# Reordering the mixer's step schedule and reassigning PSUM banks for the gate and Fourier-branch products

A Trainium2 kernel in raw Bass, reviewed for correctness before it was run.

## The reference

~~~python
import jax, jax.numpy as jnp
from jax import lax
import numpy as np
D_MODEL = 1024
BATCH = 1
SEQ = 512
DEPTH = 1
N_HEADS = 8
N_KV = 2
GQ = N_HEADS // N_KV
HD = 64
Q_WIDTH = N_HEADS * HD
KV_WIDTH = N_KV * HD
WINDOW = 128
BLK = 128
N_FGROUPS = 4
FG_DIM = 128
F_WIDTH = N_FGROUPS * FG_DIM
N_BUCKETS = 32
MAX_DIST = 128
D_FF = 2816
EPS = 1e-6
NEG = -1e30
IN_WIDTH = Q_WIDTH + 2 * KV_WIDTH + F_WIDTH + 2 * D_MODEL
kernel_name = "hybrid_window_gqa_fnet_gated_macaron"
def _rms(x, g):
    xf = x.astype(jnp.float32)
    y = xf * lax.rsqrt(jnp.mean(xf * xf, axis=-1, keepdims=True) + EPS)
    return (y * g.astype(jnp.float32)).astype(x.dtype)
def _swiglu(h, w_up, w_down):
    gate, up = jnp.split(h @ w_up, 2, axis=-1)
    return (jax.nn.silu(gate) * up) @ w_down
def _t5_bucket_and_rel():
    rel = (np.arange(3 * BLK)[None, :] - BLK) - np.arange(BLK)[:, None]
    half = N_BUCKETS // 2
    max_exact = half // 2
    ret = (rel > 0).astype(np.int32) * half
    n = np.abs(rel)
    n_safe = np.maximum(n, 1).astype(np.float32)
    large = max_exact + (np.log(n_safe / max_exact) / np.log(MAX_DIST / max_exact)
                         * (half - max_exact)).astype(np.int32)
    large = np.minimum(large, half - 1)
    bucket = ret + np.where(n < max_exact, n, large)
    return rel, bucket.astype(np.int32)
def _window_attention(q, k, v, sink, rel_bias):
    B, S = q.shape[0], q.shape[1]
    nb = S // BLK
    qb = q.reshape(B, nb, BLK, N_KV, GQ, HD).astype(jnp.float32)
    pad = ((0, 0), (BLK, BLK), (0, 0))
    kp = jnp.pad(k, pad).reshape(B, nb + 2, BLK, N_KV, HD)
    vp = jnp.pad(v, pad).reshape(B, nb + 2, BLK, N_KV, HD)
    def win(t):
        return jnp.concatenate([t[:, :-2], t[:, 1:-1], t[:, 2:]], axis=2).astype(jnp.float32)
    kw, vw = win(kp), win(vp)
    s = jnp.einsum('bnqkgd,bnjkd->bnkgqj', qb, kw) * (HD ** -0.5)
    rel, bucket = _t5_bucket_and_rel()
    bias = rel_bias.astype(jnp.float32)[bucket]
    bias = jnp.transpose(bias, (2, 0, 1)).reshape(N_KV, GQ, BLK, 3 * BLK)
    key_idx = np.arange(nb)[:, None] * BLK - BLK + np.arange(3 * BLK)[None, :]
    mask = (np.abs(rel) <= WINDOW)[None] & ((key_idx >= 0) & (key_idx < S))[:, None, :]
    mask = jnp.asarray(mask)[None, :, None, None]
    s = jnp.where(mask, s + bias, NEG)
    sk = sink.astype(jnp.float32).reshape(1, 1, N_KV, GQ, 1, 1)
    m = jnp.maximum(s.max(axis=-1, keepdims=True), sk)
    p = jnp.exp(s - m)
    w = p / (p.sum(axis=-1, keepdims=True) + jnp.exp(sk - m))
    o = jnp.einsum('bnkgqj,bnjkd->bnqkgd', w, vw)
    return o.reshape(B, S, Q_WIDTH).astype(q.dtype)
def _fourier_mix(f):
    B, S = f.shape[0], f.shape[1]
    fg = f.astype(jnp.float32).reshape(B, S, N_FGROUPS, FG_DIM)
    y = jnp.fft.fft2(fg, axes=(1, 3), norm="ortho").real
    return y.reshape(B, S, F_WIDTH).astype(f.dtype)
def setup_inputs(seed: int = 0) -> dict:
    key = jax.random.key(seed)
    ks = jax.random.split(key, 20)
    f32 = jnp.float32
    def w(k, shape, fan_in):
        return jax.random.normal(k, shape, f32) * (fan_in ** -0.5)
    def gain(k, shape):
        return 1.0 + 0.02 * jax.random.normal(k, shape, f32)
    return {
        "x": jax.random.normal(ks[0], (BATCH, SEQ, D_MODEL), f32),
        "g_ffn1": gain(ks[1], (DEPTH, D_MODEL)),
        "w_up1": w(ks[2], (DEPTH, D_MODEL, 2 * D_FF), D_MODEL),
        "w_down1": w(ks[3], (DEPTH, D_FF, D_MODEL), D_FF),
        "g_mix": gain(ks[4], (DEPTH, D_MODEL)),
        "w_in": w(ks[5], (DEPTH, D_MODEL, IN_WIDTH), D_MODEL),
        "b_gate": 0.01 * jax.random.normal(ks[6], (DEPTH, 2 * D_MODEL), f32),
        "sink": 0.5 * jax.random.normal(ks[7], (DEPTH, N_HEADS), f32),
        "rel_bias": 0.5 * jax.random.normal(ks[8], (N_BUCKETS, N_HEADS), f32),
        "w_branch_a": w(ks[9], (DEPTH, Q_WIDTH, D_MODEL), Q_WIDTH),
        "w_branch_b": w(ks[10], (DEPTH, F_WIDTH, D_MODEL), F_WIDTH),
        "w_out": w(ks[11], (DEPTH, D_MODEL, D_MODEL), D_MODEL),
        "g_ffn2": gain(ks[12], (DEPTH, D_MODEL)),
        "w_up2": w(ks[13], (DEPTH, D_MODEL, 2 * D_FF), D_MODEL),
        "w_down2": w(ks[14], (DEPTH, D_FF, D_MODEL), D_FF),
        "g_final": gain(ks[15], (D_MODEL,)),
    }
def reference(x, g_ffn1, w_up1, w_down1, g_mix, w_in, b_gate, sink, rel_bias,
              w_branch_a, w_branch_b, w_out, g_ffn2, w_up2, w_down2, g_final):
    o_q = Q_WIDTH
    o_k = o_q + KV_WIDTH
    o_v = o_k + KV_WIDTH
    o_f = o_v + F_WIDTH
    for l in range(DEPTH):
        x = x + 0.5 * _swiglu(_rms(x, g_ffn1[l]), w_up1[l], w_down1[l])
        h = _rms(x, g_mix[l])
        z = h @ w_in[l]
        q, k, v = z[..., :o_q], z[..., o_q:o_k], z[..., o_k:o_v]
        f = z[..., o_v:o_f]
        gates = jax.nn.sigmoid(z[..., o_f:] + b_gate[l])
        gate_a, gate_b = gates[..., :D_MODEL], gates[..., D_MODEL:]
        y_a = _window_attention(q, k, v, sink[l], rel_bias) @ w_branch_a[l]
        y_b = _fourier_mix(f) @ w_branch_b[l]
        x = x + (gate_a * y_a + gate_b * y_b) @ w_out[l]
        x = x + 0.5 * _swiglu(_rms(x, g_ffn2[l]), w_up2[l], w_down2[l])
    return _rms(x, g_final)
_drawn_inputs = setup_inputs
def setup_inputs(seed=0):
    import zlib
    import numpy as np
    out = dict(_drawn_inputs(seed))
    spreads = {}
    factors = {'g_ffn1': 6.11,
     'g_mix': 7.208,
     'b_gate': 64.0,
     'sink': 8.0,
     'g_ffn2': 7.717,
     'g_final': 8.168}
    for name, (base, spread) in spreads.items():
        noise = np.random.default_rng([zlib.crc32(name.encode()), seed]).standard_normal(out[name].shape)
        drawn = base * np.exp(spread * noise) if base else spread * noise
        out[name] = __import__('jax').numpy.asarray(drawn.astype(out[name].dtype))
    for name, factor in factors.items():
        out[name] = (out[name] * factor).astype(out[name].dtype)
    return out
~~~

## The kernel before

This version passed the check below.

Parts that the change does not touch are left out, as marked.

~~~python
from contextlib import ExitStack
import numpy as np
import concourse.bass as bass
from concourse import mybir
F32 = mybir.dt.float32
F32R = mybir.dt.float32r
ACT = mybir.ActivationFunctionType
ALU = mybir.AluOpType
P = 128
SEQ, D_MODEL, D_FF = 512, 1024, 2816
N_HEADS, N_KV, HD = 8, 2, 64
GQ = N_HEADS // N_KV
BLK = WINDOW = 128
N_BUCKETS, MAX_DIST = 32, 128
N_FGROUPS, FG_DIM = 4, 128
Q_WIDTH, KV_WIDTH, F_WIDTH = N_HEADS * HD, N_KV * HD, N_FGROUPS * FG_DIM
EPS, NEG = 1e-6, -1e30
DK = D_MODEL // P
FK = D_FF // P
TB = SEQ // P
SLOTS = 4
BANKS = 4
DOWN_TILES = [list(range(14, 20)), list(range(2, 8)), list(range(8, 14)), [20, 21, 0, 1]]
DOWN_PARTS = [len(tiles) for tiles in DOWN_TILES]
assert sorted(sum(DOWN_TILES, [])) == list(range(FK)) and len(DOWN_PARTS) == SLOTS
DIRECT = 6
PAIRS = FK - DIRECT
assert DIRECT % 2 == 0 and PAIRS % 2 == 0
UP_GRANULES = 2 * DIRECT + SLOTS * PAIRS
G_UP = [0, None]
G_DOWN = [UP_GRANULES, None]
G_F = G_DOWN[0] + SLOTS * DK
G_K = G_F + N_FGROUPS
G_V, G_Q = G_K + 1, G_K + 2
G_B = G_Q + GQ
G_A = G_B + 2 * DK
G_OUT = G_A + 2 * DK
G_UP[1] = G_OUT + DK
G_DOWN[1] = G_UP[1] + UP_GRANULES
G_WIN = [g + 2 * DIRECT for g in G_UP]
G_END = G_DOWN[1] + SLOTS * DK
O_UP = [0, None]
O_DOWN = [2 * DIRECT, None]
O_F = O_DOWN[0] + DK
O_K = O_F + N_FGROUPS
O_V, O_Q = O_K + 1, O_K + 2
O_B = O_Q + GQ
O_A = O_B + 2 * DK
O_OUT = O_A + 2 * DK
O_UP[1] = O_OUT + DK
O_DOWN[1] = O_UP[1] + 2 * DIRECT
NORM_FFN1, NORM_MIX, NORM_FFN2, NORM_FINAL = range(4)
B_SUM, B_RSTD = 4, 5
B_CH, B_POS = 4, 6
B_S = 4
B_PT, B_O = [2, 6], 3
B_B = [1, 0, 7]
HALF = SEQ // 2
T_B11, T_2, T_B21, T_4, T_1, T_3, T_B22, T_B12 = range(8)
T_HI_ORDER = [T_B11, T_1, T_B21, T_2, T_4, T_3, T_B22]
T_LO_ORDER = [T_B11, T_2, T_B21, T_4, T_1, T_3, T_B22]
HK = DK // 2
G0, G1, G2, G3 = range(4)
W_X, W_Y = [4, 5], [6, 7]
CONV = [7, 8, 9, 1, 2, 3, 4, 5, 6, 0, 10]
NPOS = SEQ // 2 + 2
CH_AT = TB * 2 * NPOS
TABLE = CH_AT + 2 * FG_DIM
X_BANKS = 6
X_ORDER = [("h", 0), ("w", 0), ("h", 1), ("h", 2), ("x", 0), ("h", 3), ("h", 4), ("x", 1), ("h", 5),
           ("h", 6), ("s", 0), ("h", 7), ("x", 2), ("w", 1), ("x", 3), ("x", 4), ("s", 1), ("s", 2),
           ("s", 3), ("x", 5), ("x", 6), ("x", 7), ("w", 2), ("s", 4), ("s", 5), ("s", 6), ("s", 7),
           ("w", 3)]
NREL = 2 * WINDOW + 1
ROWS = 4 * DK + 2 * DK
def t5_buckets():
    rel = np.arange(-WINDOW, WINDOW + 1)
    half = N_BUCKETS // 2
    max_exact = half // 2
    n = np.abs(rel)
    n_safe = np.maximum(n, 1).astype(np.float32)
    large = max_exact + (np.log(n_safe / max_exact) / np.log(MAX_DIST / max_exact)
                         * (half - max_exact)).astype(np.int32)
    large = np.minimum(large, half - 1)
    return (rel > 0).astype(np.int32) * half + np.where(n < max_exact, n, large)
def shape_constants():
    s, k = np.arange(SEQ)[:, None], np.arange(NPOS)[None, :]
    turn = 2 * np.pi * ((s * k) % SEQ) / SEQ
    scale = 1.0 / np.sqrt(SEQ * FG_DIM)
    pos = np.concatenate([np.cos(turn) * scale, -np.sin(turn) * scale], axis=1)
    pos = pos.reshape(TB, P, 2 * NPOS).transpose(1, 0, 2).reshape(P, CH_AT)
    c = np.arange(FG_DIM)
    turn = 2 * np.pi * ((c[:, None] * c[None, :]) % FG_DIM) / FG_DIM
    tables = np.concatenate([pos, np.cos(turn), np.sin(turn)], axis=1).astype(np.float32)
    onehot = np.zeros((N_BUCKETS, NREL + 1), np.float32)
    onehot[t5_buckets(), NREL - 1 - np.arange(NREL)] = 1.0
    return {"tables": tables, "onehot": onehot}
def window(nb):
    blocks = [TB - 1 - j for j in (nb + 1, nb, nb - 1) if 0 <= j < TB]
    return blocks, blocks[0] - (TB - 2 - nb)
MIXER = """
    f 0; f 1; f 2; f 3; channels 0; k; v; positions 0; channels 1; q 0; positions 1; channels 2; q 1;
    positions 2; channels 3; q 2; turn_v; positions 3; q 3;
    scores 0 0; scores 0 1; gate_b 0 0 0; gate_b 0 0 1; scores 0 2; scores 0 3; max 0; gate_b 0 0 2; exp 0;
    scores 1 0; normalize 0; gate_b 0 0 3; gate_b 0 1 0; scores 1 1; turn 0 0; turn 0 1; scores 1 2;
    gate_b 0 1 1; values 0 0; scores 1 3; max 1; values 0 1; exp 1; normalize 1; gate_b 0 1 2; gate_b 0 1 3;
    branch_b 0 0 0; sigmoid 0;
    scores 2 0; scores 2 1; turn 1 0; branch_b 0 0 1; turn 1 1; branch_b 0 1 0; values 1 0; values 1 1;
    scores 2 2; scores 2 3; max 2; take_b 0 0; exp 2; normalize 2; branch_b 0 1 1; gate_b 1 0 0; gate_b 1 0 1;
    take_b 0 1; gate_b 1 0 2; gate_b 1 0 3; turn 2 0; turn 2 1;
    scores 3 0; scores 3 1; gate_b 1 1 0; values 2 0; turn 2 2; values 2 1; scores 3 2; scores 3 3; max 3;
    exp 3; normalize 3; gate_b 1 1 1; gate_b 1 1 2; gate_b 1 1 3; values 2 2; sigmoid 1;
    scores 4 0; branch_b 1 0 0; turn 3 0; turn 3 1; scores 4 1; branch_b 1 0 1; values 3 0; turn 3 2;
    values 3 1; scores 4 2; scores 4 3; max 4; exp 4; take_b 1 0; branch_b 1 1 0; normalize 4; values 3 2;
    branch_b 1 1 1; gate_b 2 0 0;
    scores 5 0; scores 5 1; take_b 1 1; gate_b 2 0 1; turn 4 0; turn 4 1; gate_b 2 0 2; gate_b 2 0 3;
    values 4 0; values 4 1; turn 4 2; scores 5 2; scores 5 3; max 5; exp 5; normalize 5; gate_b 2 1 0;
    values 4 2; gate_b 2 1 1; gate_b 2 1 2; gate_b 2 1 3; branch_b 2 0 0; turn 5 0; turn 5 1;
    scores 6 0; scores 6 1; values 5 0; turn 5 2; values 5 1; scores 6 2; scores 6 3; max 6; exp 6;
    branch_b 2 0 1; values 5 2; normalize 6; branch_b 2 1 0; branch_b 2 1 1; sigmoid 2; take_b 2 0; take_b 2 1;
    gate_b 3 0 0; gate_b 3 0 1; turn 6 0;
    scores 7 0; turn 6 1; gate_b 3 0 2; scores 7 1; values 6 0; scores 7 2; scores 7 3; values 6 1; max 7;
    exp 7; normalize 7; gate_b 3 0 3; gate_b 3 1 0; gate_b 3 1 1; gate_b 3 1 2; gate_b 3 1 3; turn 7 0;
    turn 7 1; branch_b 3 0 0; branch_b 3 0 1; values 7 0; branch_b 3 1 0; values 7 1; branch_b 3 1 1;
    sigmoid 3; take_b 3 0; take_b 3 1;
"""
def mixer_schedule():
    words = [step.split() for step in MIXER.replace("\n", " ").split(";") if step.strip()]
    return [(kind, *map(int, numbers)) for kind, *numbers in words]
def granule_tiles(g):
    for down in G_DOWN:
        if down <= g < down + SLOTS * DK:
            return DOWN_PARTS[(g - down) % SLOTS]
    if G_B <= g < G_A and (g - G_B) % SLOTS >= 2 or G_A <= g < G_OUT and (g - G_A) % 2:
        return GQ
    return DK
def landed(g):
    return 16 * (g // SLOTS + 1 - PAIRS * sum(g >= down for down in G_DOWN))
def window_count(q, group):
    if group == G3:
        return SLOTS * (q + 1) - (q == PAIRS - 1)
    if group == G0:
        return SLOTS * q - 1 if q else 0
    return SLOTS * q + group
def turn_index(u, b):
    return sum(len(window(v // N_KV)[0]) for v in range(u)) + b
def build(nc, io):
    x, out = io["x"], io["out"]
    w_up = [io["w_up1"][0].rearrange("(k p) n -> p k n", p=P), io["w_up2"][0].rearrange("(k p) n -> p k n", p=P)]
    w_down = [io["w_down1"][0].rearrange("(k p) n -> p k n", p=P), io["w_down2"][0].rearrange("(k p) n -> p k n", p=P)]
    w_in = io["w_in"][0].rearrange("(k p) n -> p k n", p=P)
    w_a = io["w_branch_a"][0]
    w_b = io["w_branch_b"][0].rearrange("(k p) n -> p k n", p=P)
    w_out = io["w_out"][0].rearrange("(k p) n -> p k n", p=P)
    bias_rows = nc.dram_tensor("bias_rows", [N_HEADS, SEQ], F32, kind="Internal").ap()
    steps = mixer_schedule()
    with ExitStack() as ctx:
        base = 16512
        at = [base]
        TILE_AT = SEQ * 4
        def place(name, shape, dt, offset=None):
            here = at[0] if offset is None else offset
            size = int(np.prod(shape[1:])) * 4
            t = nc.alloc_sbuf_tensor_at(name, shape, dt, offset=here)
            if offset is None:
                at[0] = here + (size + 31) // 32 * 32
            return t, here, (size + 31) // 32 * 32
        even_t, _, _ = place("even_t", [P, NPOS], F32)
        consts, _, _ = place("consts", [P, ROWS], F32)
        warm, _, _ = place("warm", [P, 2], F32)
        sink, _, _ = place("sink", [P, N_HEADS], F32)
        half, _, _ = place("half", [P, TB], F32)
        var, _, _ = place("var", [P, TB], F32)
        rinv, _, _ = place("rinv", [P, TB], F32)
        mx, _, _ = place("mx", [P, 2, GQ], F32)
        negm, _, _ = place("negm", [P, 2, GQ], F32)
        sdiff, _, _ = place("sdiff", [P, 2, GQ], F32)
        psumr, _, _ = place("psumr", [P, 2, GQ], F32)
        esink, _, _ = place("esink", [P, 2, GQ], F32)
        den, _, _ = place("den", [P, 2, GQ], F32)
        rden, _, _ = place("rden", [P, 2, GQ], F32)
        at[0] = (at[0] + TILE_AT - 1) // TILE_AT * TILE_AT
        xT, _, _ = place("xT", [P, DK * SEQ], F32)
        h_hi, h_at, _ = place("h_hi", [P, DK * SEQ], F32R)
        h_lo, _, _ = place("h_lo", [P, DK * SEQ], F32R)
        t_sum, _, _ = place("t_sum", [P, 8, HK, HALF], F32, h_at)
        t_lo, _, _ = place("t_lo", [P, 7, HK, HALF], F32R, h_at)
        raw, _, _ = place("raw", [P, SLOTS, DK, P], F32)
        w_hi, _, _ = place("w_hi", [P, SLOTS, DK, P], F32R)
        w_lo, _, _ = place("w_lo", [P, SLOTS, DK, P], F32R)
        rstd, _, _ = place("rstd", [P, SEQ], F32)
        ssum, ssum_at, _ = place("ssum", [P, SEQ], F32)
        sq, _, _ = place("sq", [P, 2, SEQ], F32)
        p1_t, _, p1_size = place("p1_t", [P, 2, HALF], F32, ssum_at)
        u2_t, _, u2_size = place("u2_t", [P, 2, HALF], F32, ssum_at + p1_size)
        u3_t, _, _ = place("u3_t", [P, HALF], F32, ssum_at + p1_size + u2_size)
        ga_t, _, _ = place("ga_t", [P, SEQ], F32)
        gb_t, _, _ = place("gb_t", [P, SEQ], F32)
        ua_t, ua_at, _ = place("ua_t", [P, SEQ], F32)
        ub_t, _, _ = place("ub_t", [P, SEQ], F32)
        bias_row, br_at, _ = place("bias_row", [N_HEADS, SEQ], F32)
        assert br_at + SEQ * 4 == ua_at + 3 * SEQ * 4
        gate_t, up_t = [ga_t, gb_t], [ua_t, ub_t]
        s_a, _, _ = place("s_a", [P, GQ, 3 * BLK], F32, ssum_at)
        s_b, _, _ = place("s_b", [P, GQ, 3 * BLK], F32, ua_at)
        s_t = [s_a, s_b]
        y_t, _, _ = place("y_t", [P, SEQ], F32)
        rows = y_t
        ident, _, _ = place("ident", [P, P], F32)
        ones, _, _ = place("ones", [P, P], F32)
        assert at[0] % (TILE_AT // 2) == 0
        a_hi, act_at, a_size = place("a_hi", [P, FK * SEQ], F32R)
        a_lo, al_at, _ = place("a_lo", [P, FK * SEQ], F32R)
        a_t, _, _ = place("a_t", [P, FK * SEQ], F32, al_at)
        hf_at = al_at + (FK - 2 * DK) * SEQ * 4
        assert FK - 2 * DK >= DIRECT
        hf_hi, _, _ = place("hf_hi", [P, DK * SEQ], F32R, hf_at)
        hf_lo, _, _ = place("hf_lo", [P, DK * SEQ], F32R, hf_at + DK * SEQ * 4)
        t_hi, _, t_size = place("t_hi", [P, 7, HK, HALF], F32R, act_at)
        raw_b, _, raw_size = place("raw_b", [P, SLOTS, DK, P], F32, act_at + t_size)
        assert t_size + raw_size <= a_size
        pair_raw = [raw_b, raw]
        assert at[0] <= nc.sbuf_usable_end, (at[0], nc.sbuf_usable_end)
        act_end = at[0]
        x_rows, _, xr_size = place("x_rows", [P, TB, D_MODEL], F32, act_at)
        gain_rows, gr_at, gr_size = place("gain_rows", [DK, P], F32, h_at)
        table_b, tb_at, tb_size = place("table_b", [N_BUCKETS, N_HEADS], F32, gr_at + gr_size)
        onehot, _, _ = place("onehot", [N_BUCKETS, NREL + 1], F32, tb_at + tb_size)
        here = [act_at]
        def reuse(name, shape, dt):
# ... lines 231 to 256 left out
        banks = [ctx.enter_context(nc.psum_tensor(f"bank{i}", [P, SEQ], F32)) for i in range(8)]
        def sem(name):
            return ctx.enter_context(nc.semaphore(name))
# ... lines 260 to 431 left out
        def _(act):
# ... lines 433 to 615 left out
            for r in range(2):
# ... lines 617 to 631 left out
                for step in steps:
# ... lines 633 to 654 left out
                    elif kind == "q":
# ... lines 656 to 660 left out
                        last.then_inc(proj_hi_ready, 1)
                    elif kind == "turn_v":
                        act.wait_ge(v_turned, 1)
                        copy(v_hi[:, :, :], banks[B_CH][:, :]).then_inc(v_hi_ready, 1)
                    elif kind == "channels":
                        grp = step[1]
                        for i in range(2):
                            act.wait_ge(ab_done, 2 * grp + i + 1)
                            copy(ab_hi[:, 2 * i:2 * i + 2, :], banks[B_CH + i][:, :]).then_inc(ab_hi_ready, 1)
                    elif kind == "positions":
                        grp = step[1]
                        act.wait_ge(even_done, grp + 1)
# ... lines 673 to 676 left out
                        copy(fy_hi[:, grp, :], y_t[:, :]).then_inc(y_hi_ready, 1)
                    elif kind == "exp":
                        u = step[1]
                        width = len(window(u // N_KV)[0]) * BLK
# ... lines 681 to 685 left out
                        nc.scalar.activation(esink[:, u % 2, :], sdiff[:, u % 2, :], ACT.Exp).then_inc(exp_ready, 1)
                    elif kind == "turn":
                        t = turn_index(*step[1:])
                        act.wait_ge(pt_done, t + 1)
                        if t >= 2:
                            act.wait_ge(pt_used, t - 1)
                        copy(pt_hi[:, t % 2, :], banks[B_PT[t % 2]][:, :]).then_inc(pt_hi_ready, 1)
                    elif kind == "values":
                        u, b = step[1:]
                        nb, kv = u // N_KV, u % N_KV
                        if b == len(window(nb)[0]) - 1:
                            rows_v = slice(kv * HD, (kv + 1) * HD)
                            act.wait_ge(pt_used, turn_index(u, b) + 1)
                            copy(qo_hi[rows_v, :, nb * BLK:(nb + 1) * BLK],
                                 banks[B_O][rows_v, :].rearrange("p (c q) -> p c q", c=GQ)
                                 ).then_inc(o_hi_ready, 1)
                    elif kind == "gate_b" and step[3] == 3:
                        split_hi(G_B + SLOTS * step[1] + step[2] + SLOTS)
                    elif kind == "sigmoid":
                        pair = step[1]
                        for i in range(2):
                            b = 5 * DK + 2 * pair + i
                            act.wait_ge(out_read, O_B + SLOTS * pair + i + 1)
                            nc.scalar.activation(gate_t[i][:, :], gate_t[i][:, :], ACT.Sigmoid,
                                                 bias=consts[:, b:b + 1]).then_inc(gate_ready, 1)
                    elif kind == "branch_b" and step[3] == 1:
                        split_hi(G_B + SLOTS * step[1] + 2 + step[2] + SLOTS)
                def mix(pair, n=SLOTS):
# ... lines 714 to 749 left out
        def _(dve):
# ... lines 751 to 976 left out
            for r in range(2):
# ... lines 978 to 988 left out
                for step in steps:
# ... lines 990 to 1016 left out
                    elif kind == "q":
# ... lines 1018 to 1026 left out
                        last.then_inc(proj_lo_ready, 1)
                    elif kind == "turn_v":
                        dve.wait_ge(v_hi_ready, 1)
                        lo(v_lo[:, :, :], banks[B_CH][:, :].rearrange("p (t d) -> p t d", t=TB),
                           v_hi[:, :, :]).then_inc(v_lo_ready, 1)
                    elif kind == "channels":
                        grp = step[1]
                        for i in range(2):
                            dve.wait_ge(ab_hi_ready, 2 * grp + i + 1)
                            lo(ab_lo[:, 2 * i:2 * i + 2, :],
                               banks[B_CH + i][:, :].rearrange("p (t d) -> p t d", t=2),
                               ab_hi[:, 2 * i:2 * i + 2, :]).then_inc(ab_lo_ready, 1)
                    elif kind == "positions":
                        grp, h = step[1], SEQ // 2
                        dve.wait_ge(odd_done, grp + 1)
# ... lines 1042 to 1047 left out
                        lo(fy_lo[:, grp, :], y_t[:, :], fy_hi[:, grp, :]).then_inc(y_lo_ready, 1)
                    elif kind == "scores":
                        u, c = step[1:]
                        nb, kv, b = u // N_KV, u % N_KV, u % 2
# ... lines 1052 to 1057 left out
                        vec.tensor_tensor_reduce(
                            out=s_t[b][:, c, 0:width], in0=banks[B_S + c % 2][:, 0:width],
                            in1=bias[:, GQ * kv + c, w0 * BLK:w0 * BLK + width], scale=1.0, scalar=NEG,
                            op0=ALU.add, op1=ALU.max, accum_out=mx[:, b, c:c + 1]).then_inc(s_read, 1)
                    elif kind == "max":
                        u = step[1]
                        b, kv = u % 2, u % N_KV
                        sk = sink[:, GQ * kv:GQ * (kv + 1)]
                        dve.wait_ge(s_read, GQ * (u + 1))
                        vec.tensor_tensor(mx[:, b, :], mx[:, b, :], sk, ALU.max).then_inc(max_ready, 1)
                        dve.wait_ge(max_ready, 3 * u + 1)
                        vec.tensor_scalar(negm[:, b, :], mx[:, b, :], -1.0, None, ALU.mult).then_inc(max_ready, 1)
                        vec.tensor_tensor(sdiff[:, b, :], sk, mx[:, b, :], ALU.subtract).then_inc(max_ready, 1)
                    elif kind == "normalize":
                        u = step[1]
                        b = u % 2
# ... lines 1074 to 1082 left out
                        last.then_inc(probs_ready, 1)
                    elif kind == "turn":
                        t = turn_index(*step[1:])
                        dve.wait_ge(pt_hi_ready, t + 1)
                        lo(pt_lo[:, t % 2, :], banks[B_PT[t % 2]][:, :], pt_hi[:, t % 2, :]).then_inc(pt_lo_ready, 1)
                    elif kind == "values":
                        u, b = step[1:]
                        nb, kv = u // N_KV, u % N_KV
                        if b == len(window(nb)[0]) - 1:
                            rows_v, cols = slice(kv * HD, (kv + 1) * HD), slice(nb * BLK, (nb + 1) * BLK)
                            dve.wait_ge(o_hi_ready, u + 1)
                            lo(qo_lo[rows_v, :, cols],
                               banks[B_O][rows_v, :].rearrange("p (c q) -> p c q", c=GQ),
                               qo_hi[rows_v, :, cols]).then_inc(o_lo_ready, 1)
                    elif kind == "gate_b" and step[3] == 3:
                        g, i = G_B + SLOTS * step[1] + step[2], step[2]
                        split_lo(g + SLOTS)
                        dve.wait_ge(w_used, g + 1)
                        bank = banks[B_B[(g - G_B) % 3]]
                        if step[1]:
                            dve.wait_ge(out_read, O_B + g - G_B - 1)
                        vec.tensor_tensor(gate_t[i][:, :], bank[:, :], rstd[:, :], ALU.mult).then_inc(out_read, 1)
                    elif kind == "branch_b" and step[3] == 1:
                        pair, i = step[1:3]
                        split_lo(G_B + SLOTS * pair + 2 + i + SLOTS)
                    elif kind == "take_b":
                        pair, i = step[1:]
                        dve.wait_ge(w_used, G_B + SLOTS * pair + 2 + i + 1)
                        dve.wait_ge(gate_ready, 2 * pair + i + 1)
                        bank = banks[B_B[(SLOTS * pair + 2 + i) % 3]]
                        vec.tensor_tensor(tile(mix_b, 2 * pair + i), bank[:, :], gate_t[i][:, :],
                                          ALU.mult).then_inc(out_read, 1)
# ... lines 1115 to 1195 left out
        def _(pe):
# ... lines 1197 to 1349 left out
            def ffn_down(r, it, first=False, last=False, n=2 * SLOTS):
                for c in range(2):
# ... lines 1352 to 1357 left out
                    for j in range(SLOTS):
                        g = G_DOWN[r] + SLOTS * c + j
                        if first and c == 0:
                            if j == 1:
                                last_product(r, PAIRS - 1)
                            need = len(CONV) * r + 1 + max(CONV.index(i // 2) for i in DOWN_TILES[j])
                            pe.wait_ge(a_hi_ready, need)
                            pe.wait_ge(a_lo_ready, need)
# ... lines 1366 to 1369 left out
            for r in range(2):
# ... lines 1371 to 1374 left out
                pair_frame(r, 1)
                with pe.Fori(0, PAIRS // 2 - 1) as it:
                    pair_frame(r, 2, it)
                    pair_frame(r, 3, it)
                ffn_down(r, 0, first=True)
                with pe.Fori(1, DK // 2 - r) as it:
                    ffn_down(r, it)
                if r == 1:
                    ffn_down(r, DK // 2 - 1, last=True)
                    break
                for step in steps:
                    kind = step[0]
                    if kind == "f":
                        grp = step[1]
                        o = O_F + grp
                        pe.wait_ge(out_read, o - 1 if grp < 2 else o - 3)
                        granule(G_F + grp, banks[o % BANKS][:, :], h_parts, by_tile=grp == 0,
                                x_ready_at=h_ready(NORM_MIX) if grp == 0 else None)
                        if grp == 0:
                            sum_squares(NORM_MIX)
                        if grp == 1:
                            spread_factors(NORM_MIX)
                    elif kind in ("k", "v", "q"):
                        i = {"k": 0, "v": 1, "q": 2}[kind] + (step[1] if kind == "q" else 0)
                        o = O_K + i
                        pe.wait_ge(out_read, o - 3)
                        granule(G_K + i, banks[o % BANKS][:, :], h_parts)
                    elif kind == "turn_v":
                        pe.wait_ge(out_read, O_V + 1)
                        pe.wait_ge(ab_lo_ready, 2 * N_FGROUPS)
                        for t in range(TB):
                            mm = nc.tensor.transpose(banks[B_CH][:, t * P:(t + 1) * P], ua_t[:, t * P:(t + 1) * P],
                                                     ident[:, :])
                        mm.then_inc(v_turned, 1)
                    elif kind == "channels":
                        grp = step[1]
                        pe.wait_ge(proj_lo_ready, grp + 1)
                        if grp == 0:
                            pe.wait_ge(tab_lo_ready, 1)
                        else:
                            pe.wait_ge(ab_lo_ready, 2 * grp)
                        ch = slice(CH_AT, CH_AT + 2 * FG_DIM)
                        for t in range(TB):
                            tok = slice(t * P, (t + 1) * P)
                            o_ap = banks[B_CH + t // 2][:, (t % 2) * 2 * FG_DIM:(t % 2 + 1) * 2 * FG_DIM]
                            mm = passes(o_ap, [((fy_hi[:, grp, tok], fy_lo[:, grp, tok]),
                                                (tab_hi[:, ch], tab_lo[:, ch]))])
                            if t % 2:
                                mm.then_inc(ab_done, 1)
                    elif kind == "positions":
                        grp = step[1]
                        pe.wait_ge(ab_lo_ready, 2 * grp + 2)
                        if grp:
                            pe.wait_ge(y_ready, 2 * grp)
                        for odd in range(2):
                            pairs = []
                            for t in range(TB):
                                c0 = slice(odd * FG_DIM, (odd + 1) * FG_DIM)
                                k0 = (2 * t + odd) * NPOS
                                pairs.append(((ab_hi[:, t, c0], ab_lo[:, t, c0]),
                                              (tab_hi[:, k0:k0 + NPOS], tab_lo[:, k0:k0 + NPOS])))
                            passes(banks[B_POS + odd][:, 0:NPOS], pairs).then_inc(odd_done if odd else even_done, 1)
                    elif kind == "scores":
                        u, c = step[1:]
                        nb, kv = u // N_KV, u % N_KV
                        blocks, _ = window(nb)
                        keys = slice(blocks[0] * BLK, (blocks[-1] + 1) * BLK)
                        q = slice(nb * BLK, (nb + 1) * BLK)
                        if u == 0:
                            pe.wait_ge(proj_lo_ready, N_FGROUPS + 2 + c)
                            pe.wait_ge(v_lo_ready, 1)
                        if GQ * u + c >= 2:
                            pe.wait_ge(s_read, GQ * u + c - 1)
                        s_bank = banks[B_S + c % 2][:, 0:len(blocks) * BLK]
                        nc.tensor.matmul(s_bank, q_of[kv][:, c, q], kp_hi[:, kv, keys], start=True, stop=False)
                        nc.tensor.matmul(s_bank, q_of[kv][:, c, q], kp_lo[:, kv, keys], start=False,
                                         stop=True).then_inc(s_done, 1)
                    elif kind == "turn":
                        u, b = step[1:]
                        t = turn_index(u, b)
                        pe.wait_ge(probs_ready, u + 1)
                        if t >= 2:
                            pe.wait_ge(pt_lo_ready, t - 1)
                        elif t == 0:
                            pe.wait_ge(out_read, O_Q + 1)
                            pe.wait_ge(y_ready, 2 * N_FGROUPS)
                        for c in range(GQ):
                            mm = nc.tensor.transpose(banks[B_PT[t % 2]][:, c * BLK:(c + 1) * BLK],
                                                     s_t[u % 2][:, c, b * BLK:(b + 1) * BLK], ident[:, :])
                        mm.then_inc(pt_done, 1)
                    elif kind == "values":
                        u, b = step[1:]
                        t = turn_index(u, b)
                        blocks, _ = window(u // N_KV)
                        blk = blocks[b]
                        if t == 0:
                            pe.wait_ge(out_read, O_Q + 2)
                        if b == 0 and u >= 1:
                            pe.wait_ge(o_lo_ready, u)
                        o_bank = banks[B_O][:, :]
                        pe.wait_ge(pt_hi_ready, t + 1)
                        nc.tensor.matmul(o_bank, v_hi[:, blk, :], pt_hi[:, t % 2, :], start=b == 0, stop=False)
                        nc.tensor.matmul(o_bank, v_lo[:, blk, :], pt_hi[:, t % 2, :], start=False, stop=False)
                        pe.wait_ge(pt_lo_ready, t + 1)
                        nc.tensor.matmul(o_bank, v_hi[:, blk, :], pt_lo[:, t % 2, :], start=False,
                                         stop=b == len(blocks) - 1).then_inc(pt_used, 1)
                    elif kind == "gate_b":
                        pair, i, quarter = step[1:]
                        n = SLOTS * pair + i
                        if quarter == 0:
                            pe.wait_ge(out_read, O_B + n - 2 if n else O_B)
                        granule(G_B + n, banks[B_B[n % 3]][:, :], h_parts, first=quarter == 0, last=quarter == 3,
                                tiles=range(2 * quarter, 2 * quarter + 2), done=quarter == 3)
                    elif kind == "branch_b":
                        pair, i, half_ = step[1:]
                        n = SLOTS * pair + 2 + i
                        if half_ == 0:
                            pe.wait_ge(out_read, O_B + n - 2)
                            if n == 2:
                                pe.wait_ge(y_ready, 2 * N_FGROUPS)
                            pe.wait_ge(y_lo_ready, N_FGROUPS)
                        granule(G_B + n, banks[B_B[n % 3]][:, :],
                                lambda k: (fy_hi[:, k, :], fy_lo[:, k, :]), first=half_ == 0, last=half_ == 1,
                                tiles=range(2 * half_, 2 * half_ + 2), done=half_ == 1)
                with pe.Fori(0, DK // 2) as pair:
                    pe.wait_ge(pt_lo_ready, turn_index(TB * N_KV, 0))
                    for j in range(SLOTS):
                        if j == 1:
                            pe.wait_ge(o_lo_ready, TB * N_KV)
                        o = O_A + j
                        pe.wait_ge(out_read, o - 3 + SLOTS * pair)
                        granule(G_A + j, banks[o % BANKS][:, :],
                                (lambda k: (qo_hi[:, k, :], qo_lo[:, k, :])) if j % 2 else h_parts,
                                it=pair, n=SLOTS)
                def mixed_ready(k):
                    if k == 0 or k == DK - 1:
                        need = DK - 1 if k == 0 else DK
                        pe.wait_ge(m_hi_ready, need)
                        pe.wait_ge(m_lo_ready, need)
                for j in range(DK):
                    o = O_OUT + j
                    pe.wait_ge(out_read, o - 3)
                    granule(G_OUT + j, banks[o % BANKS][:, :], lambda k: (tile(m_hi, k), tile(m_lo, k)),
                            x_ready_at=mixed_ready if j == 0 else None, by_tile=j == 0)
            def finish(h):
                pe.wait_ge(sum_added, (DK - 1) * (NORM_FINAL + 1) - 1)
                if h:
                    pe.wait_ge(var_ready, NORM_FINAL + 1)
                for last_one in (False, True):
                    if last_one:
                        pe.wait_ge(last_squared, h + 1)
                    for t in (2 * h, 2 * h + 1):
                        squares = sq[:, 1, t * P:(t + 1) * P] if last_one else ssum[:, t * P:(t + 1) * P]
                        mm = nc.tensor.matmul(banks[B_SUM][:, 2 * t:2 * t + 2], squares, ones[:, 0:2],
                                              start=not last_one and t == 2 * h, stop=last_one and t == 2 * h + 1)
                mm.then_inc(sum_done, 1)
                pe.wait_ge(last_scaled, h + 1)
                pe.wait_ge(y_rows_ready, DK - 2 + h)
                for t in (2 * h, 2 * h + 1):
                    mm = nc.tensor.transpose(banks[7][:, t * P:(t + 1) * P], gate_t[1][:, t * P:(t + 1) * P],
                                             ident[:, :])
                mm.then_inc(y_turned, 1)
            pe.wait_ge(out_read, O_DOWN[1] + DK - 2)
            for h in range(2):
                for j in range(SLOTS):
                    def parts(k, tiles=DOWN_TILES[j]):
                        cols = slice(tiles[k] * SEQ + h * HALF, tiles[k] * SEQ + (h + 1) * HALF)
                        return a_hi[:, cols], a_lo[:, cols]
                    mm = granule(G_END - SLOTS + j, banks[last_bank(h)][:, h * HALF:(h + 1) * HALF], parts,
                                 first=j == 0, last=j == SLOTS - 1, done=False)
                    if j == SLOTS - 1:
                        mm.then_inc(last_done, 1)
                    if h == 0 and j == 1:
                        turn_rows(DK - 2, 0)
                    if h == 1 and j == 1:
                        finish(0)
            finish(1)
INPUTS = ["x", "g_ffn1", "w_up1", "w_down1", "g_mix", "w_in", "b_gate", "sink", "rel_bias", "w_branch_a",
          "w_branch_b", "w_out", "g_ffn2", "w_up2", "w_down2", "g_final"]
def kernel(**inputs):
    import concourse.bacc as bacc
    from concourse.bass_utils import run_bass_kernel_spmd
    nc = bacc.Bacc("TRN2", target_bir_lowering=False, num_devices=1)
    arrays, io = {}, {}
    host = {name: np.ascontiguousarray(inputs[name]) for name in INPUTS}
    host.update(shape_constants())
    for name, a in host.items():
        arrays[f"in_{name}_dram"] = a
        io[name] = nc.dram_tensor(f"in_{name}_dram", a.shape, mybir.dt.from_np(a.dtype), kind="ExternalInput").ap()
    io["out"] = nc.dram_tensor("out_dram", (1, SEQ, D_MODEL), F32, kind="ExternalOutput").ap()
    build(nc, io)
    r = run_bass_kernel_spmd(nc, [arrays], core_ids=[0])
    return r.results[0]["out_dram"]
~~~

## The change

The mixer interleaves attention units with gate and branch matmuls through one step list that TensorE, ScalarE and VectorE follow. This version starts the first two score products before the last query projection and moves several gate, branch, score and value steps, so that TensorE has work while ScalarE and VectorE finish softmax and splits. `B_B` becomes `[0, 1, 7]`, so the first gate product needs only the bank of `q 2`, not that of `q 3`. The waits of the first two gate products and of the third product in the following loop are adjusted to match.

~~~diff
--- before.py
+++ after.py
@@ -53,9 +53,9 @@
 B_SUM, B_RSTD = 4, 5
 B_CH, B_POS = 4, 6
 B_S = 4
 B_PT, B_O = [2, 6], 3
-B_B = [1, 0, 7]
+B_B = [0, 1, 7]
 HALF = SEQ // 2
 T_B11, T_2, T_B21, T_4, T_1, T_3, T_B22, T_B12 = range(8)
 T_HI_ORDER = [T_B11, T_1, T_B21, T_2, T_4, T_3, T_B22]
 T_LO_ORDER = [T_B11, T_2, T_B21, T_4, T_1, T_3, T_B22]
@@ -99,26 +99,25 @@
     blocks = [TB - 1 - j for j in (nb + 1, nb, nb - 1) if 0 <= j < TB]
     return blocks, blocks[0] - (TB - 2 - nb)
 MIXER = """
     f 0; f 1; f 2; f 3; channels 0; k; v; positions 0; channels 1; q 0; positions 1; channels 2; q 1;
-    positions 2; channels 3; q 2; turn_v; positions 3; q 3;
-    scores 0 0; scores 0 1; gate_b 0 0 0; gate_b 0 0 1; scores 0 2; scores 0 3; max 0; gate_b 0 0 2; exp 0;
+    positions 2; channels 3; q 2; turn_v; positions 3; scores 0 0; scores 0 1; q 3;
+    gate_b 0 0 0; scores 0 2; scores 0 3; max 0; gate_b 0 0 1; gate_b 0 0 2; exp 0;
     scores 1 0; normalize 0; gate_b 0 0 3; gate_b 0 1 0; scores 1 1; turn 0 0; turn 0 1; scores 1 2;
-    gate_b 0 1 1; values 0 0; scores 1 3; max 1; values 0 1; exp 1; normalize 1; gate_b 0 1 2; gate_b 0 1 3;
-    branch_b 0 0 0; sigmoid 0;
-    scores 2 0; scores 2 1; turn 1 0; branch_b 0 0 1; turn 1 1; branch_b 0 1 0; values 1 0; values 1 1;
-    scores 2 2; scores 2 3; max 2; take_b 0 0; exp 2; normalize 2; branch_b 0 1 1; gate_b 1 0 0; gate_b 1 0 1;
+    gate_b 0 1 1; values 0 0; scores 1 3; max 1; gate_b 0 1 2; values 0 1; exp 1; normalize 1; gate_b 0 1 3; branch_b 0 0 0; sigmoid 0;
+    scores 2 0; scores 2 1; turn 1 0; branch_b 0 0 1; turn 1 1; branch_b 0 1 0; values 1 0; scores 2 2; scores 2 3;
+    values 1 1; max 2; take_b 0 0; exp 2; normalize 2; branch_b 0 1 1; gate_b 1 0 0; gate_b 1 0 1;
     take_b 0 1; gate_b 1 0 2; gate_b 1 0 3; turn 2 0; turn 2 1;
-    scores 3 0; scores 3 1; gate_b 1 1 0; values 2 0; turn 2 2; values 2 1; scores 3 2; scores 3 3; max 3;
-    exp 3; normalize 3; gate_b 1 1 1; gate_b 1 1 2; gate_b 1 1 3; values 2 2; sigmoid 1;
+    scores 3 0; scores 3 1; gate_b 1 1 0; values 2 0; turn 2 2; scores 3 2; scores 3 3; values 2 1; max 3;
+    exp 3; normalize 3; gate_b 1 1 1; gate_b 1 1 2; values 2 2; gate_b 1 1 3; sigmoid 1;
     scores 4 0; branch_b 1 0 0; turn 3 0; turn 3 1; scores 4 1; branch_b 1 0 1; values 3 0; turn 3 2;
-    values 3 1; scores 4 2; scores 4 3; max 4; exp 4; take_b 1 0; branch_b 1 1 0; normalize 4; values 3 2;
+    scores 4 2; scores 4 3; values 3 1; max 4; exp 4; take_b 1 0; branch_b 1 1 0; normalize 4; values 3 2;
     branch_b 1 1 1; gate_b 2 0 0;
-    scores 5 0; scores 5 1; take_b 1 1; gate_b 2 0 1; turn 4 0; turn 4 1; gate_b 2 0 2; gate_b 2 0 3;
-    values 4 0; values 4 1; turn 4 2; scores 5 2; scores 5 3; max 5; exp 5; normalize 5; gate_b 2 1 0;
+    scores 5 0; scores 5 1; take_b 1 1; gate_b 2 0 1; turn 4 0; turn 4 1; gate_b 2 0 2; values 4 0; gate_b 2 0 3;
+    turn 4 2; values 4 1; scores 5 2; scores 5 3; max 5; exp 5; normalize 5; gate_b 2 1 0;
     values 4 2; gate_b 2 1 1; gate_b 2 1 2; gate_b 2 1 3; branch_b 2 0 0; turn 5 0; turn 5 1;
-    scores 6 0; scores 6 1; values 5 0; turn 5 2; values 5 1; scores 6 2; scores 6 3; max 6; exp 6;
-    branch_b 2 0 1; values 5 2; normalize 6; branch_b 2 1 0; branch_b 2 1 1; sigmoid 2; take_b 2 0; take_b 2 1;
+    scores 6 0; scores 6 1; branch_b 2 0 1; values 5 0; turn 5 2; scores 6 2; scores 6 3; values 5 1; max 6; exp 6;
+    branch_b 2 1 0; values 5 2; normalize 6; branch_b 2 1 1; sigmoid 2; take_b 2 0; take_b 2 1;
     gate_b 3 0 0; gate_b 3 0 1; turn 6 0;
     scores 7 0; turn 6 1; gate_b 3 0 2; scores 7 1; values 6 0; scores 7 2; scores 7 3; values 6 1; max 7;
     exp 7; normalize 7; gate_b 3 0 3; gate_b 3 1 0; gate_b 3 1 1; gate_b 3 1 2; gate_b 3 1 3; turn 7 0;
     turn 7 1; branch_b 3 0 0; branch_b 3 0 1; values 7 0; branch_b 3 1 0; values 7 1; branch_b 3 1 1;
@@ -1481,9 +1480,9 @@
                     elif kind == "gate_b":
                         pair, i, quarter = step[1:]
                         n = SLOTS * pair + i
                         if quarter == 0:
-                            pe.wait_ge(out_read, O_B + n - 2 if n else O_B)
+                            pe.wait_ge(out_read, O_B + n - 2 if n > 1 else O_B - 1 + n)
                         granule(G_B + n, banks[B_B[n % 3]][:, :], h_parts, first=quarter == 0, last=quarter == 3,
                                 tiles=range(2 * quarter, 2 * quarter + 2), done=quarter == 3)
                     elif kind == "branch_b":
                         pair, i, half_ = step[1:]
@@ -1501,9 +1500,9 @@
                     for j in range(SLOTS):
                         if j == 1:
                             pe.wait_ge(o_lo_ready, TB * N_KV)
                         o = O_A + j
-                        pe.wait_ge(out_read, o - 3 + SLOTS * pair)
+                        pe.wait_ge(out_read, o - (2 if j == 2 else 3) + SLOTS * pair)
                         granule(G_A + j, banks[o % BANKS][:, :],
                                 (lambda k: (qo_hi[:, k, :], qo_lo[:, k, :])) if j % 2 else h_parts,
                                 it=pair, n=SLOTS)
                 def mixed_ready(k):
~~~

## The check

The check is the build for the chip, then a run in the instruction-level simulator with its race detector on. The run must end, and the outputs must be finite and agree with the reference within bounds. The ways it can end:

A. it passes
B. a data race: two accesses to the same memory (SBUF, PSUM or DRAM) that nothing orders, a PSUM bank conflict among them
C. a semaphore race: a wait that different increments can meet, or an increment or clear that is not ordered with a wait and can change what the wait sees
D. deadlock or hang: instructions wait on each other for ever, whether the build finds the cycle, the simulator stops, or the run times out
E. NaN or inf turns up in an output or on the way
F. wrong values: finite, but they differ from the reference by more than the check allows
G. a read of memory that was never written or still holds another tile's data, or an access out of bounds
H. the build refuses the kernel: no space, an operand or instruction that the hardware rules do not allow, or a check of the builder such as low-precision accumulation
I. the chip stops the program with an error

## The review, before the run

Constants: O_Q = 26, O_B = 30, O_A = 46, O_OUT = 62. `out_read` reaches o + 1 once product o has been read.

**Banks 0 and 1 on entry.** `q 2` is o = 28 in bank 0 and `q 3` is o = 29 in bank 1.
- With `B_B = [0, 1, 7]`, n = 0 writes bank 0 and waits for O_B - 1 = 29, so `q 2` has been read.
- n = 1 writes bank 1 and waits for 30, so `q 3` has been read.
- n = 2 writes bank 7, which `positions` used. `y_ready >= 8` still guards it.

**Steady state.** For n > 2 the wait O_B + n - 2 means that product n - 3, the last user of the same bank, has been read. VectorE indexes `B_B` with the same n in `gate_b` and `take_b`. Reads stay in the order n = 0..15 in the new list, so the counts keep their meaning. Each product that a wait names is read at an earlier list position: n = 5 needs `take_b 0 0`, n = 6 needs `take_b 0 1`, n = 9 needs `take_b 1 0`, n = 11 needs `gate_b 2 0 3`.

**Leaving to the G_A loop.** Banks are 2, 3, 0, 1 for j = 0..3.
- Bank 0's last user is now n = 15 (15 % 3 = 0), so j = 2 needs out_read >= 46. The new `o - 2` gives 48 - 2 = 46; the old 45 would have raced.
- Bank 1's last user is n = 13, and j = 3 waits for 46.
- Banks 2 and 3 keep the `pt_lo_ready` and `o_lo_ready` waits.
- In later trips j = 2 waits for 46 + 4·pair, the read of the previous trip's j = 3. TensorE has already issued that product, and the read should need nothing from the new j = 2. Look-ahead shrinks, but no cycle appears.

**Scores before `q 3`.**
- `scores 0 c` waits for `proj_lo_ready` 6 + c: four f, k, then `q c`. Scores 0 0 and 0 1 therefore need only `q 0` and `q 1`; 0 3 needs 9 and follows `q 3`.
- Bank 4 is guarded by `v_lo_ready`. Bank 5 was cleared by `turn_v`'s wait for all eight `ab_lo_ready`.
- `q 3` on VectorE now follows two score reads, which need TensorE scores already ahead of `q 3`. No cycle.

**Transposed-probability buffers.** ScalarE's turn t waits for `pt_used >= t - 1`, so values t - 2 should precede turn t. Over t = 0..19 this holds. The tight cases are turn 2 2 (t = 6) after values 2 0, turn 3 2 (9) after values 3 0, turn 4 2 (12) after values 4 0, and turn 5 2 (15) after values 5 0.

**Score tiles.** Unit u reuses the tile of u - 2. All turns of u - 2 precede `scores u 0` in the list.

**Query/output storage.** The name `qo_hi` suggests that outputs overwrite queries. The last values step of each even unit (0 1, 2 2, 4 2, 6 1) still follows `scores u+1 3`, and TensorE runs in order, so an overlay would stay safe.

**bank 3.** `values` with b = 0 waits for `o_lo_ready >= u`. The moved last values steps still precede the next unit's first.

**Weights and gates.** Product completion stays in granule order, so `w_used` thresholds hold. Splits stay at the final quarter or half. Each sigmoid follows both gate reads, and each `take_b` follows its sigmoid and branch.

**Step list.** No step is lost or repeated. The arithmetic is unchanged.

**Least trusted place.** `q 3` now runs after scores 0 0 and 0 1 have been stored in `s_a`, which overlays `ssum` and `sq`. The fp32 temporary of `q` is in omitted lines. If it lay in the first 3072 bytes of that region, it would destroy live scores. `ua_t` holds v until `turn_v`, and the free `ga_t`, `gb_t` and `ub_t` are the natural homes, none of them in `s_a`. A bias-load wait tied to `q 3` is a smaller unknown of the same kind.

Chances: A 86%, B 5%, C 1%, D 3%, E 1%, F 3%, G 0.5%, H 0.4%, I 0.1%.

Forecast: A

## The result

The version passed the check. It also gave the right result on a Trainium2 chip.

## An earlier try

An earlier version of this change failed with a data race:

~~~text
PsumBankConflict: PSUM bank conflict (core 0): PE WRITE(bank0) and the earlier DVE READ(bank0) both use PSUM bank 0, partitions 0-31, and nothing orders them: the earlier instruction is DVE instruction #569 and engine PE is only synchronized with DVE instructions through #568. Two engines may not access one 2048-byte PSUM bank within the same 32-partition quadrant at the same time, reads included and whether or not their bytes overlap (here partitions 0-127 on DVE and 0-127 on PE): the bank is one single-ported RAM per partition and the hardware does not arbitrate. On trn2 the NEFF runs to completion and NRT reports TRAINIUM_NC_ERROR_TYPE_PSUM_COLLISION (NRT_EXEC_COMPLETED_WITH_ERR, code 1004), a colliding read can return corrupted data and a colliding Activation or DVE write is mostly dropped; measured for every pairing of a PE write, an Activation read or write and a DVE read or write in one block, clean across quadrants and across banks. Order the two with a semaphore wait, or put them on different banks. (neuron-cc's scheduler fences such pairs, in a pass concourse does not run; Tile serializes the accesses to each PSUM bank.)
[cut]
~~~

From that version to this one:

~~~diff
--- before.py
+++ after.py
@@ -1495,19 +1495,19 @@
                         granule(G_B + n, banks[B_B[n % 3]][:, :],
                                 lambda k: (fy_hi[:, k, :], fy_lo[:, k, :]), first=half_ == 0, last=half_ == 1,
                                 tiles=range(2 * half_, 2 * half_ + 2), done=half_ == 1)
                 with pe.Fori(0, DK // 2) as pair:
                     pe.wait_ge(pt_lo_ready, turn_index(TB * N_KV, 0))
                     for j in range(SLOTS):
                         if j == 1:
                             pe.wait_ge(o_lo_ready, TB * N_KV)
                         o = O_A + j
-                        pe.wait_ge(out_read, o - 3 + SLOTS * pair)
+                        pe.wait_ge(out_read, o - (2 if j == 2 else 3) + SLOTS * pair)
                         granule(G_A + j, banks[o % BANKS][:, :],
                                 (lambda k: (qo_hi[:, k, :], qo_lo[:, k, :])) if j % 2 else h_parts,
                                 it=pair, n=SLOTS)
                 def mixed_ready(k):
                     if k == 0 or k == DK - 1:
                         need = DK - 1 if k == 0 else DK
                         pe.wait_ge(m_hi_ready, need)
                         pe.wait_ge(m_lo_ready, need)
                 for j in range(DK):
~~~

## Which parts matter

Each of these was run through the same check:

- the change without its part at lines 1485 to 1485 (from `pe.wait_ge(out_read, O_B + n - 2 if n else O_B)`) of the kernel before: passed the check
- the change without its part at lines 1505 to 1505 (from `pe.wait_ge(out_read, o - 3 + SLOTS * pair)`) of the kernel before: failed with a data race ("PsumBankConflict: PSUM bank conflict (core 0): PE WRITE(bank0) and the earlier DVE READ(bank0) both use PSUM bank 0, partitions 0-31, and nothing orders them: the earlier instruction is DVE instruction #569 and engine PE is only synchronized with DVE instructions through #568. Two engines may not access one 2048-byte PSUM bank within the same 32-partition quadrant at the same time, reads included and whether or not their bytes overlap (here partitions 0-127 on DVE and 0-127 on PE): the bank is one single-ported RAM per partition and the hardware does not")

## Why

The change turns on which product last used a PSUM bank, so the `out_read` counts decide it. From the listing, O_Q = 26, O_B = 30 and O_A = 46, and `out_read` reaches o + 1 once product o has been read.

**Entry to the gate products.**
- `q 2` is o = 28 in bank 0 and `q 3` is o = 29 in bank 1.
- Under `B_B = [0, 1, 7]`, n = 0 writes bank 0 and n = 1 writes bank 1.
- The new `O_B - 1 + n` gives 29 for n = 0 and 30 for n = 1, which are exactly the reads of `q 2` and `q 3`.

The run that kept the old line here passed. That line waits for 30 at n = 0 and 29 at n = 1. The second value is too low for bank 1 alone, but TensorE has already passed 30 at n = 0. This part is therefore not needed for correctness; it only lets n = 0 start one read earlier. Lowering n = 0 to 29 while leaving n = 1 at 29 would leave bank 1 without an `out_read` wait of its own; `scores 0 3`, which stands between them and waits for `proj_lo_ready` 9, may still order it after the read of `q 3` (not run).

**Exit into the G_A loop.**
- Banks `o % BANKS` for j = 0..3 are 2, 3, 0, 1.
- Under the old `B_B`, n = 13 was the last user of bank 0 and n = 15 the last of bank 1. The waits of 45 at j = 2 and 46 at j = 3 covered both, since n = 13 is product 43 and n = 15 is product 45.
- The swap makes n = 15, product 45, the last user of bank 0. Now j = 2 needs `out_read >= 46`, and `o - (2 if j == 2 else 3)` with o = 48 supplies it.

The earlier try and the run without this part, which by the printed diff differ from this version in this line alone, failed here. The message is a PE write against a DVE read of bank 0, with the read at #569 and PE synchronized "only" through #568. That is one DVE instruction short, which fits the count: `take_b 3 0`, the read of product 44, stands directly before `take_b 3 1`, the read of product 45, in the step list.

In later trips j = 2 waits for 46 + 4·pair, the read of the previous trip's j = 3. Bank 0 itself would need only 45 + 4·pair, so the fix is one read stricter than those trips require. It ended without deadlock.

**Steady state.** For n > 2, `O_B + n - 2` still means that product n - 3, the previous user of the same entry of the three-bank ring, has been read. The period is three whatever the order of the banks, and the reads stay in the order of n.

**The moved steps.**
- `scores 0 0` and `scores 0 1` wait for `proj_lo_ready` 6 and 7, which need no projection after `q 0` and `q 1`. `scores 0 3` needs 9 and still follows `q 3`.
- ScalarE's turn t waits for `pt_used >= t - 1`. Each moved `values` step t - 2 still stands before turn t in the list; for example, `values 2 0` precedes `turn 2 2`.
- The printed waits of the moved steps name work at earlier list positions, or an earlier stage of the same step on another engine, so they form no cycle. Putting `turn 2 2` before `values 2 0` would make ScalarE's wait name a later list position, and this argument would no longer apply (not run).

**What stays open.** The omitted lines hold the fp32 temporary of `q` and the remaining waits. The pass shows no conflict there, but not which line prevents one. No timing is shown, so any gain in overlap is not established.

## On a chip

This version also gave the right result on a Trainium2 chip, so the simulator's pass is backed by that run. The PSUM page of the Trainium skill states that the hardware neither arbitrates nor stalls when two engines meet in one bank and quadrant, so the safety of bank 0 rests on the semaphore wait in the code and not on lucky timing. Nothing shown says how often the chip run was repeated.

## The review in hindsight

The review was right, and the deciding step was the exit into the G_A loop: "the new `o - 2` gives 48 - 2 = 46; the old 45 would have raced." The earlier try and the run with that part left out, which are the same code by the printed diff, confirm it, down to the bank and the single missing DVE instruction.

It also found the right counts at entry, 29 and 30. It did not say that the old entry wait would have been safe too, because the wait of 30 at n = 0 covers n = 1 by TensorE's program order. That is a small gap, since it leaves two edited waits looking equally necessary when only one is.

The place it trusted least, the temporary of `q 3` against live scores in `s_a`, lies in omitted lines. The run showed no fault there.

## What to carry to other kernels

When a ring of PSUM banks is permuted, recompute the last user of each bank where another bank mapping takes over, on both sides of the ring. The steady-state waits depend on the period and on the order in which products are read, and can stay right while a boundary wait falls one read short, as the failing run here did. Test each edited wait separately as well: one edit can be needed for safety while another only moves a wait to a later product on the same engine, where the old waits taken together were already enough.
